# A change to a kernel

A Trainium2 kernel in Tile. Each change is traced through the code before it is run; then its result is given, and at the end why.

## The inputs

From the reference program:

~~~python
D_MODEL = 1024
BATCH = 1
SEQ = 256
DEPTH = 2
HEAD_DIM = 64
N_A_LAYERS = DEPTH // 2
N_B_LAYERS = DEPTH - N_A_LAYERS
DIFF_HEADS = D_MODEL // (2 * HEAD_DIM)
DIL_GROUPS = ((128, 1), (512, 4), (2048, 16))
N_GROUPS = len(DIL_GROUPS)
DIL_HEADS = D_MODEL // HEAD_DIM
D_FF = 4 * D_MODEL
ROPE_THETA = 10000.0
BLOCK = 128
LAM_STD = 0.1
EPS = 1e-6
kernel_name = 'yoco_diffattn_dilated_hybrid'
_drawn_inputs = setup_inputs
def setup_inputs(seed: int = 0) -> dict:
    key = jax.random.key(seed)
    ks = jax.random.split(key, 21)
    f32 = jnp.float32
    nA, nB, G, D = N_A_LAYERS, N_B_LAYERS, N_GROUPS, HEAD_DIM
    def w(k, shape, fan_in):
        return jax.random.normal(k, shape, f32) * (fan_in ** -0.5)
    def gain(k, shape):
        return 1.0 + 0.02 * jax.random.normal(k, shape, f32)
    return {
        'x': jax.random.normal(ks[0], (BATCH, SEQ, D_MODEL), f32),
        'a_norm': gain(ks[1], (nA, D_MODEL)),
        'a_w_qkv': w(ks[2], (nA, D_MODEL, 3 * D_MODEL), D_MODEL),
        'a_q_gain': gain(ks[3], (nA, D)),
        'a_k_gain': gain(ks[4], (nA, D)),
        'a_lam_q1': LAM_STD * jax.random.normal(ks[5], (nA, D), f32),
        'a_lam_k1': LAM_STD * jax.random.normal(ks[6], (nA, D), f32),
        'a_lam_q2': LAM_STD * jax.random.normal(ks[7], (nA, D), f32),
        'a_lam_k2': LAM_STD * jax.random.normal(ks[8], (nA, D), f32),
        'a_sub_gain': gain(ks[9], (nA, 2 * D)),
        'a_w_o': w(ks[10], (nA, D_MODEL, D_MODEL), D_MODEL),
        'kv_norm': gain(ks[11], (D_MODEL,)),
        'kv_w': w(ks[12], (D_MODEL, 2 * G * DIL_HEADS * D), D_MODEL),
        'kv_k_gain': gain(ks[13], (G, D)),
        'b_norm': gain(ks[14], (nB, D_MODEL)),
        'b_w_q': w(ks[15], (nB, D_MODEL, G * DIL_HEADS * D), D_MODEL),
        'b_q_gain': gain(ks[16], (nB, G, D)),
        'b_w_o': w(ks[17], (nB, DIL_HEADS * D, D_MODEL), DIL_HEADS * D),
        'm_norm': gain(ks[18], (DEPTH, D_MODEL)),
        'm_w_up': w(ks[19], (DEPTH, D_MODEL, D_FF), D_MODEL),
        'm_w_down': w(ks[20], (DEPTH, D_FF, D_MODEL), D_FF),
    }
def setup_inputs(seed=0):
    import zlib
    import numpy as np
    out = dict(_drawn_inputs(seed))
    spreads = {}
    factors = {'a_q_gain': 3.164,
     'a_k_gain': 4.032,
     'a_lam_q1': 8.0,
     'a_sub_gain': 3.535,
     'kv_norm': 8.0,
     'kv_k_gain': 8.0,
     'b_norm': 8.0,
     'b_q_gain': 8.0,
     'm_norm': 2.679}
    for name, (base, spread) in spreads.items():
        noise = np.random.default_rng([zlib.crc32(name.encode()), seed]).standard_normal(out[name].shape)
        drawn = base * np.exp(spread * noise) if base else spread * noise
        out[name] = __import__('jax').numpy.asarray(drawn.astype(out[name].dtype))
    for name, factor in factors.items():
        out[name] = (out[name] * factor).astype(out[name].dtype)
    return out
~~~

## The kernel

This version passes the check below.

~~~python
import math
from contextlib import ExitStack
import numpy as np
import concourse.bass as bass
import concourse.tile as tile
from concourse import mybir
from concourse._compat import with_exitstack
F32 = mybir.dt.float32
F32R = mybir.dt.float32r
AF = mybir.ActivationFunctionType
ALU = mybir.AluOpType
AX = mybir.AxisListType
P = 128
S = 256
NT = S // P
DM = 1024
KT = DM // P
HD = 64
NH = DM // HD
HP = NH // 2
G = 3
DILATION = (1, 4, 16)
SPAN = 128
DFF = 4 * DM
FC = 256
NFC = DFF // FC
EPS = 1e-6
NEG = -1.0e30
LAM_INIT = 0.8 - 0.6 * math.exp(-0.3 * 0)
WSLOT = 2048
ORDER = np.arange(S).reshape(HD, 2, 2).transpose(1, 0, 2).reshape(S)
WAIT_A = (2, 2, 4, 2, 3)
WAIT_B = (2, 2, 2, 2, 2, 3)
SUB = ((2, 0, 1), (3, 4, 5))
class Weights:
    def __init__(self, nc, pool, chunks, raws, halves):
        self.nc, self.pool, self.chunks, self.raws, self.halves = nc, pool, chunks, raws, halves
        self.raw, self.parts = {}, {}
        self.half = 0
        self.done = 0
        self.dma = 0
    def fetch_part(self, c, i):
        src, n = self.chunks[c]
        if i == 0:
            self.raw[c] = self.pool.tile([P, WSLOT], F32, name="raw", tag="raw")
        sl = slice(i * (n // 2), (i + 1) * (n // 2))
        self.nc.sync.dma_start(self.raw[c][:, sl], src[:, sl])
        self.dma = c + 1
    def fetch(self, stop=None):
        while self.dma < min(len(self.chunks) if stop is None else stop, self.half // 2 + self.raws):
            src, n = self.chunks[self.dma]
            t = self.pool.tile([P, WSLOT], F32, name="raw", tag="raw")
            self.nc.sync.dma_start(t[:, :n], src)
            self.raw[self.dma] = t
            self.dma += 1
    def split_half(self):
        c, i = divmod(self.half, 2)
        if c >= len(self.chunks) or self.half >= self.done + self.halves:
            return False
        hi = self.pool.tile([P, WSLOT // 2], F32R, name="whi", tag="whi", bufs=self.halves)
        lo = self.pool.tile([P, WSLOT // 2], F32R, name="wlo", tag="wlo", bufs=self.halves)
        self.parts[c, i] = hi, lo
        n = self.chunks[c][1] // 2
        raw = self.raw[c][:, i * n:(i + 1) * n]
        self.nc.scalar.activation(hi[:, :n], raw, AF.Copy)
        self.nc.vector.tensor_tensor(lo[:, :n], raw, hi[:, :n].bitcast(F32), op=ALU.subtract)
        self.half += 1
        self.fetch()
        return True
    def get(self, c, i):
        while self.half <= 2 * c + i:
            assert self.split_half()
        return self.parts[c, i]
    def release(self, c, i):
        self.done = 2 * c + i + 1
    def pump(self):
        for _ in range(2):
            if self.half < self.done + self.halves - 1:
                self.split_half()
@with_exitstack
def trunk(ctx, tc, a):
    nc = tc.nc
    const = ctx.enter_context(tc.tile_pool(name="const", bufs=1))
    wpool = ctx.enter_context(tc.tile_pool(name="wpool", bufs=3))
    hpool = ctx.enter_context(tc.tile_pool(name="hpool", bufs=1))
    small = ctx.enter_context(tc.tile_pool(name="small", bufs=6))
    wk = ctx.enter_context(tc.tile_pool(name="wk", bufs=2))
    banks = ctx.enter_context(tc.tile_pool(name="banks", bufs=8, space=bass.MemoryType.PSUM))
    def accum():
        return banks.tile([P, 512], F32, name="acc", tag="bank")
    def wps():
        return banks.tile([P, 512], F32, name="wps", tag="bank")
    chunks, at = [], {}
    def plan(key, src, n):
        at[key] = len(chunks)
        chunks.append((src, n))
    def plan_mlp(layer):
        for j in range(NFC + 1):
            if j < NFC:
                plan(("up", layer, j), a["wup"][layer, j], KT * FC)
            if j > 0:
                plan(("dn", layer, j - 1), a["wdn"][layer, j - 1], 2 * DM)
    for hd in range(KT):
        for i in range(2):
            plan(("A", hd, i), a["wA"][hd, i], 4 * 384)
    for i in range(4):
        plan(("oA", i), a["woA"][i], 2 * DM)
    plan_mlp(0)
    for hp in range(HP):
        for i in range(3):
            for j in range(2):
                plan(("B", hp, i, j), a["wB"][hp, i, j], 4 * 384)
    for i in range(4):
        plan(("oB", i), a["woB"][i], 2 * DM)
    plan_mlp(1)
    W = Weights(nc, wpool, chunks, raws=3, halves=5)
    x0 = hpool.tile([P, NT, DM], F32, name="x0", tag="hKh")
    xin = a["x"].rearrange("(t p) d -> p t d", p=P)
    ident = const.tile([P, P], F32, name="ident")
    nc.sync.dma_start(ident, a["ident"])
    gcol = const.tile([P, 5 * KT + 1], F32, name="gcol")
    nc.sync.dma_start(x0[:, :, 0:512], xin[:, :, 0:512])
    nc.sync.dma_start(gcol, a["gcol"])
    W.fetch_part(0, 0)
    nc.sync.dma_start(x0[:, :, 512:], xin[:, :, 512:])
    W.fetch_part(0, 1)
    gr = hpool.tile([P, 10, HD], F32, name="gr", tag="hKl")
    ghead = gr[:, 0:2, :]
    rope = gr[:, 2:6, :].rearrange("p (t c) d -> p t c d", t=NT)
    nc.sync.dma_start(ghead, a["ghead"][None, 0:2, :].to_broadcast([P, 2, HD]))
    nc.sync.dma_start(gr[:, 2:6, :], a["rope"][:, 0:4, :])
    W.fetch(2)
    mask = const.tile([P, 10, P], F32, name="mask")
    nc.sync.dma_start(mask, a["mask"].rearrange("p (b k) -> p b k", k=P))
    lamv = gr[:, 6:10, :].rearrange("p (a b) d -> p a b d", a=2)
    nc.sync.dma_start(lamv, a["lamv"][None, :, :, :].to_broadcast([P, 2, 2, HD]))
    W.fetch()
    x = const.tile([P, NT, DM], F32, name="x")
    half = const.tile([P, 8], F32, name="half")
    nc.gpsimd.memset(half, -0.5)
    warm = const.tile([P, 1], F32, name="warm")
    nc.scalar.activation(warm, half[:, 0:1], AF.Exp)
    tabA = hpool.tile([P, NT, 2, 4, HD], F32, name="tabA", tag="tabA")
    tabB = const.tile([P, 2, NT, 2, 5, HD], F32, name="tabB")
    def tables_A():
        for t in range(NT):
            for i in range(2):
                nc.gpsimd.tensor_tensor(
                    tabA[:, t, :, 2 * i:2 * i + 2, :], rope[:, t, :, None, :].to_broadcast([P, 2, 2, HD]),
                    ghead[:, None, i:i + 1, :].to_broadcast([P, 2, 2, HD]), op=ALU.mult)
    def tables_B(ghead, rope):
        for t in range(NT):
            for i in range(2):
                for e, g, n in ((0, 1, 2), (2, 0, 3)):
                    nc.gpsimd.tensor_tensor(
                        tabB[:, i, t, :, e:e + n, :], rope[:, t, :, None, :].to_broadcast([P, 2, n, HD]),
                        ghead[:, None, G * i + g:G * i + g + n, :].to_broadcast([P, 2, n, HD]), op=ALU.mult)
    nlam = const.tile([P, 1], F32, name="nlam")
    sgain = const.tile([P, 1], F32, name="sgain")
    def lambda_():
        lprod = wk.tile([P, 2, HD], F32, name="lprod", tag="T")
        nc.vector.tensor_tensor(lprod, lamv[:, :, 0, :], lamv[:, :, 1, :], op=ALU.mult)
        ls = const.tile([P, 4], F32, name="ls")
        nc.vector.reduce_sum(ls[:, 0:2], lprod, axis=AX.X)
        le = const.tile([P, 2], F32, name="le")
        nc.scalar.activation(le, ls[:, 0:2], AF.Exp)
        nc.vector.tensor_tensor(ls[:, 2:3], le[:, 1:2], le[:, 0:1], op=ALU.subtract)
        nc.vector.tensor_scalar(nlam, ls[:, 2:3], -LAM_INIT, None, op0=ALU.add)
        nc.vector.tensor_scalar(sgain, gcol[:, 5 * KT:5 * KT + 1], 1.0 - LAM_INIT, None, op0=ALU.mult)
    active = []
    def tick():
        W.pump()
        for ent in list(active):
            if ent[1] > 0:
                ent[1] -= 1
                continue
            try:
                ent[1] = next(ent[0]) - 1
            except StopIteration:
                active.remove(ent)
    def start(gen):
        ent = [gen, 0]
        active.append(ent)
        return ent
    def finish(ent):
        while ent in active:
            tick()
    def square_sums(ssx, x, n):
        for t in range(NT):
            junk = wk.tile([P, 768], F32, name="junk", tag="T")
            nc.scalar.activation(junk[:, :512], x[:, t, n * 512:(n + 1) * 512], AF.Square,
                                 accum_out=ssx[:, n * NT + t:n * NT + t + 1])
    def rms(ssx, name, square):
        ss = small.tile([P, 8], F32, name="ssum", tag="ssum")
        nc.vector.tensor_tensor(ss[:, :NT], ssx[:, 0:NT], ssx[:, NT:2 * NT], op=ALU.add)
        ms = small.tile([P, 8], F32, name="ms", tag="ms")
        nc.vector.tensor_scalar(ms[:, :NT], ss[:, :NT], 1.0 / DM, EPS, op0=ALU.mult, op1=ALU.add)
        r = const.tile([P, 2 * NT], F32, name=name)
        if square:
            nc.vector.reciprocal(r[:, :NT], ms[:, :NT])
        else:
            nc.gpsimd.tensor_tensor(r[:, :NT], ms[:, :NT], half[:, :NT], op=ALU.pow)
            nc.vector.tensor_scalar(r[:, NT:], ms[:, :NT], EPS, None, op0=ALU.mult)
        return [r[:, t:t + 1] for t in range(2 * NT)]
    def make_hT(x, n, outs):
        pss = []
        for q in range(2):
            ps = wps()
            for k in range(2):
                kt = 4 * n + 2 * q + k
                for t in range(NT):
                    nc.tensor.transpose(ps[:, k * S + t * P:k * S + (t + 1) * P],
                                        x[:, t, kt * P:(kt + 1) * P], ident)
            pss.append(ps)
        for gi, hi, lo in outs:
            for q in range(2):
                kts = [(k, 4 * n + 2 * q + k) for k in range(2)]
                for k, kt in kts:
                    g = gcol[:, gi * KT + kt:gi * KT + kt + 1]
                    nc.scalar.activation(hi[:, kt, :], pss[q][:, k * S:(k + 1) * S], AF.Copy, scale=g)
                for k, kt in kts:
                    g = gcol[:, gi * KT + kt:gi * KT + kt + 1]
                    nc.vector.scalar_tensor_tensor(lo[:, kt, :], pss[q][:, k * S:(k + 1) * S], g,
                                                   hi[:, kt, :].bitcast(F32), op0=ALU.mult, op1=ALU.subtract)
    def pair_tiles(tag):
        hi = hpool.tile([P, KT, S], F32R, name=f"{tag}h", tag=f"{tag}h")
        lo = hpool.tile([P, KT, S], F32R, name=f"{tag}l", tag=f"{tag}l")
        return hi, lo
    def gemm_half(pss, h, key, j, i, n):
        hh, hl = h
        wh, wl = W.get(at[(*key, j)], i)
        for t in range(NT):
            tok = slice(t * P, (t + 1) * P)
            ps = pss[t][:, :n]
            for k in range(2):
                kt = 4 * j + 2 * i + k
                c = slice(k * n, (k + 1) * n)
                nc.tensor.matmul(ps, hh[:, kt, tok], wh[:, c], start=kt == 0, stop=False)
                nc.tensor.matmul(ps, hh[:, kt, tok], wl[:, c], start=False, stop=False)
                nc.tensor.matmul(ps, hl[:, kt, tok], wh[:, c], start=False, stop=kt == KT - 1)
        W.release(at[(*key, j)], i)
    def gemm(h, key, n):
        pss = [accum() for _ in range(NT)]
        for j in range(2):
            for i in range(2):
                gemm_half(pss, h, key, j, i, n)
                if not (j == 1 and i == 1):
                    tick()
        return pss
    def windows(tab):
        return bass.AP(tensor=tab.tensor, offset=tab.offset, ap=[tab.ap[0], tab.ap[1], [2 * HD, 2], [1, 3 * HD]])
    def qk_rows(ps, nsub, eps, tab):
        n = nsub * HD
        sq = wk.tile([P, 384], F32, name="sq", tag="sq")
        nc.scalar.activation(sq[:, :n], ps[:, :n], AF.Square)
        T = wk.tile([P, 2, 384], F32, name="T", tag="T")
        nc.vector.tensor_tensor(T[:, :, :n].rearrange("p c (h d) -> p c h d", h=2),
                                ps[:, None, :n].to_broadcast([P, 2, n]).rearrange("p c (h d) -> p c h d", h=2),
                                tab, op=ALU.mult)
        ss = small.tile([P, 8], F32, name="ss", tag="ss")
        nc.vector.reduce_sum(ss[:, :nsub], sq[:, :n].rearrange("p (h d) -> p h d", d=HD), axis=AX.X)
        ms = small.tile([P, 8], F32, name="ms", tag="ms")
        nc.vector.tensor_scalar(ms[:, :nsub], ss[:, :nsub], 1.0 / HD, eps, op0=ALU.mult, op1=ALU.add)
        u = T[:, 0]
        t1 = T[:, 1, :n]
        swapped = bass.AP(tensor=t1.tensor, offset=t1.offset + HD // 2,
                          ap=[t1.ap[0], [HD, nsub], [-(HD // 2), 2], [1, HD // 2]])
        nc.gpsimd.tensor_tensor(
            u[:, :n].rearrange("p (h a d) -> p h a d", a=2, d=HD // 2),
            T[:, 0, :n].rearrange("p (h a d) -> p h a d", a=2, d=HD // 2), swapped, op=ALU.add)
        f = small.tile([P, 8], F32, name="f", tag="f")
        nc.gpsimd.tensor_tensor(f[:, :nsub], ms[:, :nsub], half[:, :nsub], op=ALU.pow)
        qn = wk.tile([P, 384], F32, name="qn", tag="qn", bufs=6)
        nc.gpsimd.tensor_tensor(
            qn[:, :n].rearrange("p (h d) -> p h d", d=HD), u[:, :n].rearrange("p (h d) -> p h d", d=HD),
            f[:, :nsub, None].to_broadcast([P, nsub, HD]), op=ALU.mult)
        return qn
    def split(out_hi, out_lo, ps):
        nc.scalar.activation(out_hi, ps, AF.Copy)
        nc.vector.tensor_tensor(out_lo, ps, out_hi.bitcast(F32), op=ALU.subtract)
    def scores(ps, qh, ql, kh, kl, rows, qs, ks):
        nc.tensor.matmul(ps, qh[rows, qs], kh[rows, ks], start=True, stop=False)
        nc.tensor.matmul(ps, qh[rows, qs], kl[rows, ks], start=False, stop=False)
        nc.tensor.matmul(ps, ql[rows, qs], kh[rows, ks], start=False, stop=True)
    def block(b):
        return slice(b * P, (b + 1) * P)
    KALL = slice(S, 2 * S)
    def masked(out, ps, m, init, mx):
        nc.vector.tensor_tensor_reduce(out, ps, m, 1.0, init, ALU.add, ALU.max, mx)
    def boundary(group, add, outs, ssx, first):
        for t in range(NT):
            group(t, 0)
            add(t, 0)
            tick()
        group(0, 1)
        add(0, 1)
        make_hT(x, 0, outs)
        square_sums(ssx, x, 0)
        group(1, 1)
        add(1, 1)
        first(0)
        make_hT(x, 1, outs)
        square_sums(ssx, x, 1)
        first(1)
    class OutProj:
        def __init__(self, key, oh, ol):
            self.key, self.oh, self.ol = key, oh, ol
            self.acc = [[accum() for _ in range(2)] for _ in range(NT)]
        def mm(self, kt, t, n):
            wh, wl = W.get(at[(self.key, kt // 2)], kt % 2)
            tok = slice(t * P, (t + 1) * P)
            c = slice(n * 512, (n + 1) * 512)
            ps = self.acc[t][n]
            nc.tensor.matmul(ps, self.oh[:, kt, tok], wh[:, c], start=kt == 0, stop=False)
            nc.tensor.matmul(ps, self.oh[:, kt, tok], wl[:, c], start=False, stop=False)
            nc.tensor.matmul(ps, self.ol[:, kt, tok], wh[:, c], start=False, stop=kt == KT - 1)
        def body(self, kt):
            for t in range(NT):
                for n in range(2):
                    self.mm(kt, t, n)
                tick()
            W.release(at[(self.key, kt // 2)], kt % 2)
        def group(self, t, n):
            for kt in range(KT - 2, KT):
                self.mm(kt, t, n)
            if t == 1 and n == 1:
                W.release(at[(self.key, 3)], 1)
        def add(self, t, n):
            xs = x[:, t, n * 512:(n + 1) * 512]
            nc.vector.tensor_tensor(xs, self.acc[t][n], xs, op=ALU.add)
    class Mlp:
        def __init__(self, layer, h):
            self.layer, self.h = layer, h
            self.ps = [None, None]
        def up_mm(self, j, f, kts):
            wh, wl = W.get(at[("up", self.layer, j)], f)
            o = self.ps[f]
            for kt in kts:
                c = slice(kt * P, (kt + 1) * P)
                nc.tensor.matmul(o, wh[:, c], self.h[0][:, kt, :], start=kt == 0, stop=False)
                nc.tensor.matmul(o, wh[:, c], self.h[1][:, kt, :], start=False, stop=False)
                nc.tensor.matmul(o, wl[:, c], self.h[0][:, kt, :], start=False, stop=kt == KT - 1)
        def relu2(self, srcs):
            rl = wk.tile([P, 512], F32, name="rl", tag="sm")
            for src, sl in srcs:
                nc.scalar.activation(rl[:, sl], src, AF.Relu)
            sq = wk.tile([P, 512], F32, name="usq", tag="T")
            nc.vector.tensor_tensor(sq, rl, rl, op=ALU.mult)
            uh = wk.tile([P, 512], F32R, name="uh", tag="ph")
            ul = wk.tile([P, 512], F32R, name="ul", tag="pl")
            split(uh, ul, sq)
            return uh, ul
        def first(self, i):
            if i == 0:
                self.ps = [wps()[:, :S], wps()[:, :S]]
            for f in range(2):
                self.up_mm(0, f, range(4 * i, 4 * i + 4))
                if i == 1:
                    W.release(at[("up", self.layer, 0)], f)
                tick()
            if i == 1:
                self.u = self.relu2([(self.ps[f], slice(f * S, (f + 1) * S)) for f in range(2)])
        def up(self, j):
            ps = wps()
            self.ps = [ps[:, f * S:(f + 1) * S] for f in range(2)]
            for f in range(2):
                self.up_mm(j, f, range(KT))
                W.release(at[("up", self.layer, j)], f)
                if f == 0:
                    tick()
            u = self.relu2([(ps, slice(0, 512))])
            tick()
            return u
        def down_mm(self, j, u, f, t, n):
            dh, dl = W.get(at[("dn", self.layer, j)], f)
            uh, ul = u
            tok = slice(f * S + t * P, f * S + (t + 1) * P)
            c = slice(n * 512, (n + 1) * 512)
            first, last = j == 0 and f == 0, j == NFC - 1 and f == 1
            ps = self.acc[t][n]
            nc.tensor.matmul(ps, uh[:, tok], dh[:, c], start=first, stop=False)
            nc.tensor.matmul(ps, uh[:, tok], dl[:, c], start=False, stop=False)
            nc.tensor.matmul(ps, ul[:, tok], dh[:, c], start=False, stop=last)
        def run(self, rr):
            self.rr = rr
            u = self.u
            self.acc = [[accum() for _ in range(2)] for _ in range(NT)]
            for j in range(1, NFC):
                nu = self.up(j)
                if j == NFC - 1:
                    self.tail = [u, nu]
                    return
                for f in range(2):
                    for t in range(NT):
                        for n in range(2):
                            self.down_mm(j - 1, u, f, t, n)
                    W.release(at[("dn", self.layer, j - 1)], f)
                    tick()
                u = nu
        def group(self, t, n):
            for i in range(2):
                for f in range(2):
                    self.down_mm(NFC - 2 + i, self.tail[i], f, t, n)
            if t == 1 and n == 1:
                W.release(at[("dn", self.layer, NFC - 1)], 1)
        def add(self, t, n):
            xs = x[:, t, n * 512:(n + 1) * 512]
            nc.vector.scalar_tensor_tensor(xs, self.acc[t][n], self.rr[t], xs, op0=ALU.mult, op1=ALU.add)
    def attn_A(hd, qr, kr, vt, oh, ol):
        yield WAIT_A[0]
        tp = wps()
        for i, (tiles, c) in enumerate(((qr, 0), (kr, P))):
            for t in range(NT):
                nc.tensor.transpose(tp[:, i * S + t * P:i * S + (t + 1) * P], tiles[t][:, c:c + P], ident)
        th = wk.tile([P, 512], F32R, name="th", tag="th")
        tl = wk.tile([P, 512], F32R, name="tl", tag="tl")
        split(th, tl, tp)
        yield WAIT_A[1]
        mx = small.tile([P, 4], F32, name="mx", tag="mx")
        den = small.tile([P, 2, 2], F32, name="den", tag="den")
        sm = wk.tile([P, 2, 3 * P], F32, name="smA", tag="sm")
        for c in range(2):
            rows = slice(c * HD, (c + 1) * HD)
            sc = wps()
            scores(sc[:, 0:S], th, tl, th, tl, rows, block(1), KALL)
            scores(sc[:, S:S + P], th, tl, th, tl, rows, block(0), slice(S, S + P))
            masked(sm[:, c, 0:S], sc[:, 0:S], mask[:, 8:10, :].rearrange("p b k -> p (b k)"),
                   -3e38, mx[:, 2 + c:3 + c])
            masked(sm[:, c, S:S + P], sc[:, S:S + P], mask[:, 9, :], -3e38, mx[:, c:c + 1])
        nm = small.tile([P, 4], F32, name="nm", tag="nm")
        nc.vector.tensor_scalar(nm, mx, -(HD ** -0.5), None, op0=ALU.mult)
        for c in range(2):
            for q, cols in ((1, slice(0, S)), (0, slice(S, S + P))):
                nc.scalar.activation(sm[:, c, cols], sm[:, c, cols], AF.Exp, bias=nm[:, 2 * q + c:2 * q + c + 1],
                                     scale=HD ** -0.5, accum_out=den[:, q, c:c + 1])
        cf = small.tile([P, 2, 2], F32, name="cf", tag="cf")
        nc.vector.reciprocal(cf[:, :, 0], den[:, :, 1])
        nc.vector.scalar_tensor_tensor(cf[:, :, 0], cf[:, :, 0], nlam, den[:, :, 0], op0=ALU.mult, op1=ALU.mult)
        nc.vector.scalar_tensor_tensor(cf[:, :, 1], den[:, :, 0], EPS, den[:, :, 0], op0=ALU.mult, op1=ALU.mult)
        for q, cols in ((1, slice(0, S)), (0, slice(S, S + P))):
            nc.vector.scalar_tensor_tensor(sm[:, 0, cols], sm[:, 1, cols], cf[:, q, 0:1], sm[:, 0, cols],
                                           op0=ALU.mult, op1=ALU.add)
        yield WAIT_A[2]
        pp = wps()
        for i in range(3):
            nc.tensor.transpose(pp[:, block(i)], sm[:, 0, block(i)], ident)
        ph = wk.tile([P, 3, P], F32R, name="phA", tag="ph")
        pl = wk.tile([P, 3, P], F32R, name="plA", tag="pl")
        with tc.high_priority(100):
            split(ph, pl, pp[:, :384].rearrange("p (b q) -> p b q", b=3))
        yield WAIT_A[3]
        po = wps()
        for q in range(2):
            o2 = po[:, q * 2 * P:(q + 1) * 2 * P]
            for j in range(q + 1):
                b = j if q else 2
                nc.tensor.matmul(o2, ph[:, b], vt[:, j], start=j == 0, stop=False)
                nc.tensor.matmul(o2, pl[:, b], vt[:, j], start=False, stop=j == q)
        pov = po.rearrange("p (q l d) -> p q l d", q=2, l=2)
        oc = wk.tile([P, 2, P], F32, name="oc", tag="sq")
        nc.scalar.activation(oc, pov[:, :, 1, :], AF.Copy)
        orow = wk.tile([P, 2, P], F32, name="orow", tag="oT")
        nc.vector.tensor_tensor(orow, pov[:, :, 0, :], oc, op=ALU.add)
        oss = small.tile([P, 2], F32, name="oss", tag="oss")
        for q in range(2):
            nc.scalar.activation(oc[:, q, :], orow[:, q, :], AF.Square, accum_out=oss[:, q:q + 1])
        ms = small.tile([P, 8], F32, name="ms", tag="ms")
        nc.vector.scalar_tensor_tensor(ms[:, :2], oss, 1.0 / P, cf[:, :, 1], op0=ALU.mult, op1=ALU.add)
        ors = small.tile([P, 2], F32, name="ors", tag="ors")
        nc.gpsimd.tensor_tensor(ors, ms[:, :2], half[:, :2], op=ALU.pow)
        for q in range(2):
            nc.scalar.activation(orow[:, q, :], orow[:, q, :], AF.Copy, scale=ors[:, q:q + 1])
        yield WAIT_A[4]
        pt = wps()
        for q in range(2):
            nc.tensor.transpose(pt[:, block(q)], orow[:, q, :], ident)
        ptv = pt[:, :S].rearrange("p (m h l) -> p h m l", h=2, l=2)
        for t in range(NT):
            o = oh[:, hd, block(t)].rearrange("p (m l) -> p m l", l=2)
            nc.scalar.activation(o, ptv[:, t], AF.Copy, scale=sgain)
            nc.vector.scalar_tensor_tensor(ol[:, hd, block(t)].rearrange("p (m l) -> p m l", l=2), ptv[:, t], sgain,
                                           o.bitcast(F32), op0=ALU.mult, op1=ALU.subtract)
    def attn_B(hp, qr, kr, vts, kd, oh, ol):
        def both(hh):
            tp = wps()
            for i, tiles in enumerate((qr, kr)):
                for t in range(NT):
                    c = 4 * hh * HD
                    nc.tensor.transpose(tp[:, i * S + t * P:i * S + (t + 1) * P], tiles[t][:, c:c + P], ident)
            q2 = wk.tile([P, 2, S], F32R, name="q2", tag="q2", bufs=1)
            nc.scalar.activation(q2[:, 0], tp[:, :S], AF.Copy)
            for g in range(2):
                rows = slice(g * HD, (g + 1) * HD)
                nc.scalar.activation(kd[rows, 0, :, g, :], tp[rows, S:].rearrange("p (b k) -> p b k", b=NT), AF.Copy)
            nc.vector.tensor_tensor(q2[:, 1], tp[:, :S], q2[:, 0].bitcast(F32), op=ALU.subtract)
            for g in range(2):
                rows = slice(g * HD, (g + 1) * HD)
                nc.vector.tensor_tensor(kd[rows, 1, :, g, :], tp[rows, S:].rearrange("p (b k) -> p b k", b=NT),
                                        kd[rows, 0, :, g, :].bitcast(F32), op=ALU.subtract)
            return q2
        yield WAIT_B[0]
        tp = wps()
        for i, tiles in enumerate((qr, kr)):
            for t in range(NT):
                nc.tensor.transpose(tp[:, i * S + t * P:i * S + (t + 1) * P], tiles[t][:, P:2 * P], ident)
        th = wk.tile([P, 512], F32R, name="th", tag="th")
        tl = wk.tile([P, 512], F32R, name="tl", tag="tl")
        split(th, tl, tp)
        q2 = both(0)
        yield WAIT_B[1]
        sms = []
        for hh in range(2):
            rows = slice(hh * HD, (hh + 1) * HD)
            mx = small.tile([P, 2], F32, name="mx", tag="mx")
            den = small.tile([P, 2], F32, name="den", tag="den")
            sm = wk.tile([P, 2, 4 * P], F32, name="sm", tag="sm")
            for b in range(2):
                sc = wps()
                scores(sc[:, 0:S], th, tl, th, tl, rows, block(b), KALL)
                s2 = sc[:, S:]
                nc.tensor.matmul(s2, q2[:, 0, block(b)], kd[:, 0, b].rearrange("p g k -> p (g k)"),
                                 start=True, stop=False)
                nc.tensor.matmul(s2, q2[:, 0, block(b)], kd[:, 1, b].rearrange("p g k -> p (g k)"),
                                 start=False, stop=False)
                nc.tensor.matmul(s2, q2[:, 1, block(b)], kd[:, 0, b].rearrange("p g k -> p (g k)"),
                                 start=False, stop=True)
                masked(sm[:, b, :], sc, mask[:, 4 * b:4 * b + 4, :].rearrange("p b k -> p (b k)"),
                       -3e38, mx[:, b:b + 1])
            if hh == 0:
                q2 = both(1)
            nm = small.tile([P, 2], F32, name="nm", tag="nm")
            nc.vector.tensor_scalar(nm, mx, -(HD ** -0.5), None, op0=ALU.mult)
            for b in range(2):
                nc.scalar.activation(sm[:, b, :], sm[:, b, :], AF.Exp, bias=nm[:, b:b + 1], scale=HD ** -0.5,
                                     accum_out=den[:, b:b + 1])
            rd = small.tile([P, 2], F32, name="rd", tag="rd")
            nc.vector.reciprocal(rd, den)
            for b in range(2):
                nc.scalar.activation(sm[:, b, :], sm[:, b, :], AF.Copy, scale=rd[:, b:b + 1])
            sms.append(sm)
            yield WAIT_B[2 + hh]
        oT = wk.tile([P, S], F32, name="oT", tag="oT")
        for hh in range(2):
            rows = slice(hh * HD, (hh + 1) * HD)
            ph = wk.tile([P, 2, 4, P], F32R, name="ph", tag="ph")
            pl = wk.tile([P, 2, 4, P], F32R, name="pl", tag="pl")
            for b in range(2):
                pp = wps()
                for i in range(4):
                    nc.tensor.transpose(pp[:, block(i)], sms[hh][:, b, block(i)], ident)
                with tc.high_priority(100):
                    split(ph[:, b], pl[:, b], pp.rearrange("p (i q) -> p i q", i=4))
            yield WAIT_B[4 + hh]
            po = wps()
            pv = po[:, :S].rearrange("p (b q) -> p b q", b=2)
            lhs = [[vts[j][:, SUB[hh][g]].rearrange("p l d -> p (l d)") for j in range(NT)] for g in range(G)]
            steps = [(pv, lhs[0][0], lambda p: p[:, :, 0, :])]
            for g in (1, 2):
                for b in range(2):
                    steps.append((po[:, block(b)], lhs[g][b], lambda p, b=b, g=g: p[:, b, 1 + g, :]))
            steps.append((pv, lhs[0][1], lambda p: p[:, :, 1, :]))
            for i, (o, l, f) in enumerate(steps):
                nc.tensor.matmul(o, l, f(ph), start=i == 0, stop=False, skip_group_check=True)
                nc.tensor.matmul(o, l, f(pl), start=False, stop=i == len(steps) - 1, skip_group_check=True)
            ot = wk.tile([P, S], F32, name="ot", tag="sq")
            nc.scalar.activation(ot[rows, :], po[HD:2 * HD, :S], AF.Copy)
            nc.vector.tensor_tensor(oT[rows, :], po[0:HD, :S], ot[rows, :], op=ALU.add)
        split(oh[:, hp, :], ol[:, hp, :], oT)
    h = pair_tiles("hT")
    ssx = small.tile([P, 4], F32, name="ssx", tag="ssx")
    make_hT(x0, 0, [(0, *h)])
    W.get(0, 0)
    make_hT(x0, 1, [(0, *h)])
    W.get(0, 1)
    square_sums(ssx, x0, 0)
    square_sums(ssx, x0, 1)
    ra = rms(ssx, "rA", False)
    tables_A()
    oh, ol = pair_tiles("oT")
    gens = []
    for hd in range(KT):
        vt = wk.tile([P, NT, 2, P], F32R, name="v", tag="v", bufs=3)
        qns = []
        pss = gemm(h, ("A", hd), 384)
        for t in range(NT):
            ps = pss[t]
            qns.append(qk_rows(ps, 4, ra[NT + t], tabA[:, t].rearrange("p c (h g) d -> p c h (g d)", h=2)))
            nc.scalar.activation(vt[:, t, 0, :], ps[:, 256:384], AF.Copy, scale=ra[t])
            nc.vector.scalar_tensor_tensor(vt[:, t, 1, :], ps[:, 256:384], ra[t],
                                           vt[:, t, 0, :].bitcast(F32), op0=ALU.mult, op1=ALU.subtract)
        tick()
        if hd == 0:
            nc.sync.dma_start(x, a["xp"].rearrange("(t p) d -> p t d", p=P))
            lambda_()
        gens.append(start(attn_A(hd, qns, qns, vt, oh, ol)))
    op = OutProj("oA", oh, ol)
    for kt in range(KT - 2):
        finish(gens[kt])
        op.body(kt)
    for kt in range(KT - 2, KT):
        finish(gens[kt])
    h = pair_tiles("hT")
    ssx = small.tile([P, 4], F32, name="ssx", tag="ssx")
    mlp = Mlp(0, h)
    boundary(op.group, op.add, [(1, *h)], ssx, mlp.first)
    gr = hpool.tile([P, 10, HD], F32, name="grB", tag="oTh")
    nc.sync.dma_start(gr[:, 0:6, :], a["ghead"][None, 2:8, :].to_broadcast([P, 6, HD]))
    nc.sync.dma_start(gr[:, 6:10, :], a["rope"][:, 4:8, :])
    tables_B(gr[:, 0:6, :], gr[:, 6:10, :].rearrange("p (t c) d -> p t c d", t=NT))
    kd = hpool.tile([P, 2, NT, 2, P], F32R, name="kd", tag="tabA")
    nc.gpsimd.memset(kd.bitcast(F32), 0.0)
    mlp.run(rms(ssx, "rM0", True))
    hq = pair_tiles("hT")
    hk = pair_tiles("hK")
    ssx = small.tile([P, 4], F32, name="ssx", tag="ssx")
    acc0 = []
    def first_B(i):
        if i == 0:
            acc0.extend([accum(), accum()])
        for j in range(2):
            gemm_half(acc0, hq, ("B", 0, 0), i, j, 384)
            if not (i == 1 and j == 1):
                tick()
    boundary(mlp.group, mlp.add, [(3, *hq), (2, *hk)], ssx, first_B)
    rb = rms(ssx, "rB", False)
    oh, ol = pair_tiles("oT")
    gens = []
    for hp in range(HP):
        rows = [[None] * NT, [None] * NT]
        vts = []
        for i, hx in ((0, hq), (1, hk), (2, hk)):
            pss = acc0 if hp == 0 and i == 0 else gemm(hx, ("B", hp, i), 384)
            for t in range(NT):
                ps = pss[t]
                if i < 2:
                    rows[i][t] = qk_rows(ps, 2 * G, rb[NT + t], windows(tabB[:, i, t]))
                else:
                    vt = wk.tile([P, 2 * G, 2, HD], F32R, name="v", tag="v", bufs=3)
                    psv = ps[:, :384].rearrange("p (g d) -> p g d", d=HD)
                    nc.scalar.activation(vt[:, :, 0, :], psv, AF.Copy, scale=rb[t])
                    nc.vector.scalar_tensor_tensor(vt[:, :, 1, :], psv, rb[t], vt[:, :, 0, :].bitcast(F32),
                                                   op0=ALU.mult, op1=ALU.subtract)
                    vts.append(vt)
            tick()
        gens.append(start(attn_B(hp, rows[0], rows[1], vts, kd, oh, ol)))
    op = OutProj("oB", oh, ol)
    for kt in range(KT - 2):
        finish(gens[kt])
        op.body(kt)
    for kt in range(KT - 2, KT):
        finish(gens[kt])
    h = pair_tiles("hT")
    ssx = small.tile([P, 4], F32, name="ssx", tag="ssx")
    mlp = Mlp(1, h)
    boundary(op.group, op.add, [(4, *h)], ssx, mlp.first)
    mlp.run(rms(ssx, "rM1", True))
    out = a["out"].rearrange("(t p) d -> p t d", p=P)
    for t in range(NT):
        for n in range(2):
            mlp.group(t, n)
            mlp.add(t, n)
            nc.sync.dma_start(out[:, t, n * 512:(n + 1) * 512], x[:, t, n * 512:(n + 1) * 512])
def _consts():
    f32 = np.float32
    inv = f32(1.0) / (f32(10000.0) ** (np.arange(0, HD, 2, dtype=f32) / f32(HD)))
    ang = np.arange(S, dtype=f32)[:, None] * inv[None, :]
    c, s = np.cos(ang), np.sin(ang)
    rope = np.stack([np.concatenate([c, c], 1), np.concatenate([s, -s], 1)], 1)
    rope = np.stack([rope.reshape(NT, P, 2, HD), rope[ORDER].reshape(NT, P, 2, HD)])
    rope = np.ascontiguousarray(rope.transpose(2, 0, 1, 3, 4)).reshape(P, 8, HD).astype(f32)
    d = ORDER[:, None] - ORDER[None, :]
    m = [np.where((d >= 0) & (d % r == 0) & (d <= SPAN * r), 0.0, NEG).astype(f32) for r in DILATION]
    tok = np.arange(S)
    causal = np.where(tok[P:, None] >= tok[None, :], 0.0, NEG).astype(f32)
    mask = []
    for b in range(NT):
        blk = slice(b * P, (b + 1) * P)
        mask += [m[0][blk], m[1][blk, blk], m[2][blk, blk]]
    mask = np.concatenate(mask + [causal], axis=1)
    return {"ident": np.eye(P, dtype=f32), "rope": rope, "mask": np.ascontiguousarray(mask)}
def _layout(i):
    a = dict(_consts())
    a["x"] = np.asarray(i["x"])[0]
    a["xp"] = a["x"][ORDER]
    def col(g):
        return np.asarray(g).reshape(KT, P).T
    a["gcol"] = np.concatenate(
        [col(i["a_norm"][0]), col(i["m_norm"][0]), col(i["kv_norm"]), col(i["b_norm"][0]), col(i["m_norm"][1]),
         np.asarray(i["a_sub_gain"][0])[:, None]], axis=1)
    a["ghead"] = np.concatenate(
        [np.asarray(i["a_q_gain"]), np.asarray(i["a_k_gain"]), np.asarray(i["b_q_gain"])[0],
         np.asarray(i["kv_k_gain"])], axis=0)
    a["lamv"] = np.stack([np.stack([i["a_lam_q1"][0], i["a_lam_k1"][0]]),
                          np.stack([i["a_lam_q2"][0], i["a_lam_k2"][0]])])
    w = np.asarray(i["a_w_qkv"])[0].reshape(2, 4, P, 3, KT, P)
    a["wA"] = w.transpose(4, 0, 2, 1, 3, 5).reshape(KT, 2, P, 4 * 384)
    def kt2(w):
        return np.asarray(w).reshape(4, 2, P, DM).transpose(0, 2, 1, 3).reshape(4, P, 2 * DM)
    a["woA"] = kt2(i["a_w_o"][0])
    a["woB"] = kt2(i["b_w_o"][0])
    def heads(w):
        w = np.asarray(w).reshape(2, 4, P, G, HP, 2, HD).transpose(4, 0, 2, 1, 5, 3, 6)
        order = sorted((SUB[h][g], h, g) for h in range(2) for g in range(G))
        return np.stack([w[:, :, :, :, h, g] for _, h, g in order], axis=4).reshape(HP, 2, P, 4 * 384)
    kv = np.asarray(i["kv_w"])
    a["wB"] = np.stack([heads(i["b_w_q"][0]), heads(kv[:, :G * DM]), heads(kv[:, G * DM:])], axis=1)
    up = np.asarray(i["m_w_up"]).reshape(2, KT, P, NFC, FC // P, P)
    a["wup"] = up.transpose(0, 3, 2, 4, 1, 5).reshape(2, NFC, P, KT * FC)
    dn = np.asarray(i["m_w_down"]).reshape(2, NFC, 2, P, DM)
    a["wdn"] = dn.transpose(0, 1, 3, 2, 4).reshape(2, NFC, P, 2 * DM)
    return {k: np.ascontiguousarray(v) for k, v in a.items()}
def kernel(**inputs):
    import concourse.bacc as bacc
    from concourse.bass_utils import run_bass_kernel_spmd
    arrays = _layout(inputs)
    nc = bacc.Bacc("TRN2", target_bir_lowering=False, num_devices=1)
    aps = {n: nc.dram_tensor(f"in_{n}", v.shape, mybir.dt.from_np(v.dtype), kind="ExternalInput").ap()
           for n, v in arrays.items()}
    aps["out"] = nc.dram_tensor("out_x", (S, DM), F32, kind="ExternalOutput").ap()
    with tile.TileContext(nc) as tc:
        trunk(tc, aps)
    r = run_bass_kernel_spmd(nc, [{f"in_{n}": v for n, v in arrays.items()}], core_ids=[0])
    out = np.empty((1, S, DM), np.float32)
    out[0, ORDER] = r.results[0]["out_x"]
    return out
~~~

## The check

Each version is built for the chip and then run in the instruction-level simulator with its race detector on. The run must end, and the outputs must be finite and agree with the reference within bounds. A version can fail by a data race, a semaphore race, a deadlock, NaN or inf, wrong values, a read of memory that it has not written, or a refusal by the build. The simulator fills memory that was never written with NaN and refuses most reads of bytes that still belong to an earlier tile. Tile gives a tile its slot at its first write; tiles of one tag take their slots in the order in which the code first writes them, while other ready work may be reordered; a deadlock over slots is found when the kernel is built.

## Change 1, to the kernel above

~~~diff
--- before.py
+++ after.py
@@ -140,15 +140,14 @@
     nc.gpsimd.memset(half, -0.5)
     warm = const.tile([P, 1], F32, name="warm")
     nc.scalar.activation(warm, half[:, 0:1], AF.Exp)
-    tabA = hpool.tile([P, NT, 2, 4, HD], F32, name="tabA", tag="tabA")
-    tabB = const.tile([P, 2, NT, 2, 5, HD], F32, name="tabB")
+    tabA = hpool.tile([P, NT, 2, 4, HD], F32, name="tabA", tag="tab")
     def tables_A():
         for t in range(NT):
             for i in range(2):
                 nc.gpsimd.tensor_tensor(
                     tabA[:, t, :, 2 * i:2 * i + 2, :], rope[:, t, :, None, :].to_broadcast([P, 2, 2, HD]),
                     ghead[:, None, i:i + 1, :].to_broadcast([P, 2, 2, HD]), op=ALU.mult)
-    def tables_B(ghead, rope):
+    def tables_B(tabB, ghead, rope):
         for t in range(NT):
             for i in range(2):
                 for e, g, n in ((0, 1, 2), (2, 0, 3)):
@@ -278,10 +277,20 @@
     def split(out_hi, out_lo, ps):
         nc.scalar.activation(out_hi, ps, AF.Copy)
         nc.vector.tensor_tensor(out_lo, ps, out_hi.bitcast(F32), op=ALU.subtract)
-    def scores(ps, qh, ql, kh, kl, rows, qs, ks):
-        nc.tensor.matmul(ps, qh[rows, qs], kh[rows, ks], start=True, stop=False)
-        nc.tensor.matmul(ps, qh[rows, qs], kl[rows, ks], start=False, stop=False)
-        nc.tensor.matmul(ps, ql[rows, qs], kh[rows, ks], start=False, stop=True)
+    HALVES = [slice(c * HD, (c + 1) * HD) for c in range(2)]
+    def scores2(pss, ts, qs, ks):
+        for i, (q, k) in enumerate(((1, 0), (0, 1), (0, 0))):
+            for rows, ps, t in zip(HALVES, pss, ts):
+                nc.tensor.matmul(ps, t[q][rows, qs], t[k][rows, ks], start=i == 0, stop=i == 2)
+    def qk_T(qr, kr, c):
+        tp = wps()
+        for i, tiles in enumerate((qr, kr)):
+            for t in range(NT):
+                nc.tensor.transpose(tp[:, i * S + t * P:i * S + (t + 1) * P], tiles[t][:, c[i]:c[i] + P], ident)
+        th = wk.tile([P, 512], F32R, name="th", tag="th", bufs=4)
+        tl = wk.tile([P, 512], F32R, name="tl", tag="tl", bufs=4)
+        split(th, tl, tp)
+        return th, tl
     def block(b):
         return slice(b * P, (b + 1) * P)
     KALL = slice(S, 2 * S)
@@ -408,22 +417,16 @@
             nc.vector.scalar_tensor_tensor(xs, self.acc[t][n], self.rr[t], xs, op0=ALU.mult, op1=ALU.add)
     def attn_A(hd, qr, kr, vt, oh, ol):
         yield WAIT_A[0]
-        tp = wps()
-        for i, (tiles, c) in enumerate(((qr, 0), (kr, P))):
-            for t in range(NT):
-                nc.tensor.transpose(tp[:, i * S + t * P:i * S + (t + 1) * P], tiles[t][:, c:c + P], ident)
-        th = wk.tile([P, 512], F32R, name="th", tag="th")
-        tl = wk.tile([P, 512], F32R, name="tl", tag="tl")
-        split(th, tl, tp)
+        T = qk_T(qr, kr, (0, P))
         yield WAIT_A[1]
         mx = small.tile([P, 4], F32, name="mx", tag="mx")
         den = small.tile([P, 2, 2], F32, name="den", tag="den")
         sm = wk.tile([P, 2, 3 * P], F32, name="smA", tag="sm")
+        scs = [wps(), wps()]
+        scores2([sc[:, 0:S] for sc in scs], (T, T), block(1), KALL)
+        scores2([sc[:, S:S + P] for sc in scs], (T, T), block(0), slice(S, S + P))
         for c in range(2):
-            rows = slice(c * HD, (c + 1) * HD)
-            sc = wps()
-            scores(sc[:, 0:S], th, tl, th, tl, rows, block(1), KALL)
-            scores(sc[:, S:S + P], th, tl, th, tl, rows, block(0), slice(S, S + P))
+            sc = scs[c]
             masked(sm[:, c, 0:S], sc[:, 0:S], mask[:, 8:10, :].rearrange("p b k -> p (b k)"),
                    -3e38, mx[:, 2 + c:3 + c])
             masked(sm[:, c, S:S + P], sc[:, S:S + P], mask[:, 9, :], -3e38, mx[:, c:c + 1])
@@ -480,56 +483,28 @@
             nc.scalar.activation(o, ptv[:, t], AF.Copy, scale=sgain)
             nc.vector.scalar_tensor_tensor(ol[:, hd, block(t)].rearrange("p (m l) -> p m l", l=2), ptv[:, t], sgain,
                                            o.bitcast(F32), op0=ALU.mult, op1=ALU.subtract)
-    def attn_B(hp, qr, kr, vts, kd, oh, ol):
-        def both(hh):
-            tp = wps()
-            for i, tiles in enumerate((qr, kr)):
-                for t in range(NT):
-                    c = 4 * hh * HD
-                    nc.tensor.transpose(tp[:, i * S + t * P:i * S + (t + 1) * P], tiles[t][:, c:c + P], ident)
-            q2 = wk.tile([P, 2, S], F32R, name="q2", tag="q2", bufs=1)
-            nc.scalar.activation(q2[:, 0], tp[:, :S], AF.Copy)
-            for g in range(2):
-                rows = slice(g * HD, (g + 1) * HD)
-                nc.scalar.activation(kd[rows, 0, :, g, :], tp[rows, S:].rearrange("p (b k) -> p b k", b=NT), AF.Copy)
-            nc.vector.tensor_tensor(q2[:, 1], tp[:, :S], q2[:, 0].bitcast(F32), op=ALU.subtract)
-            for g in range(2):
-                rows = slice(g * HD, (g + 1) * HD)
-                nc.vector.tensor_tensor(kd[rows, 1, :, g, :], tp[rows, S:].rearrange("p (b k) -> p b k", b=NT),
-                                        kd[rows, 0, :, g, :].bitcast(F32), op=ALU.subtract)
-            return q2
+    def attn_B(hp, qr, kr, vts, oh, ol):
         yield WAIT_B[0]
-        tp = wps()
-        for i, tiles in enumerate((qr, kr)):
-            for t in range(NT):
-                nc.tensor.transpose(tp[:, i * S + t * P:i * S + (t + 1) * P], tiles[t][:, P:2 * P], ident)
-        th = wk.tile([P, 512], F32R, name="th", tag="th")
-        tl = wk.tile([P, 512], F32R, name="tl", tag="tl")
-        split(th, tl, tp)
-        q2 = both(0)
+        T0, T1, T2 = [qk_T(qr, kr, (c, c)) for c in (P, 0, 2 * P)]
         yield WAIT_B[1]
-        sms = []
+        mxs = [small.tile([P, 2], F32, name="mx", tag="mx") for _ in range(2)]
+        sms = [wk.tile([P, 2, 4 * P], F32, name="sm", tag="sm") for _ in range(2)]
+        for b in range(2):
+            own = slice(S + b * P, S + (b + 1) * P)
+            scs = [wps(), wps()]
+            g1, g2 = slice(S, S + P), slice(S + P, S + 2 * P)
+            scores2([sc[:, 0:S] for sc in scs], (T0, T0), block(b), KALL)
+            scores2([scs[0][:, g1], scs[1][:, g2]], (T1, T2), block(b), own)
+            scores2([scs[1][:, g1], scs[0][:, g2]], (T2, T1), block(b), own)
+            for hh in range(2):
+                masked(sms[hh][:, b, :], scs[hh], mask[:, 4 * b:4 * b + 4, :].rearrange("p b k -> p (b k)"),
+                       -3e38, mxs[hh][:, b:b + 1])
+            yield WAIT_B[2 + b]
         for hh in range(2):
-            rows = slice(hh * HD, (hh + 1) * HD)
-            mx = small.tile([P, 2], F32, name="mx", tag="mx")
+            sm = sms[hh]
             den = small.tile([P, 2], F32, name="den", tag="den")
-            sm = wk.tile([P, 2, 4 * P], F32, name="sm", tag="sm")
-            for b in range(2):
-                sc = wps()
-                scores(sc[:, 0:S], th, tl, th, tl, rows, block(b), KALL)
-                s2 = sc[:, S:]
-                nc.tensor.matmul(s2, q2[:, 0, block(b)], kd[:, 0, b].rearrange("p g k -> p (g k)"),
-                                 start=True, stop=False)
-                nc.tensor.matmul(s2, q2[:, 0, block(b)], kd[:, 1, b].rearrange("p g k -> p (g k)"),
-                                 start=False, stop=False)
-                nc.tensor.matmul(s2, q2[:, 1, block(b)], kd[:, 0, b].rearrange("p g k -> p (g k)"),
-                                 start=False, stop=True)
-                masked(sm[:, b, :], sc, mask[:, 4 * b:4 * b + 4, :].rearrange("p b k -> p (b k)"),
-                       -3e38, mx[:, b:b + 1])
-            if hh == 0:
-                q2 = both(1)
             nm = small.tile([P, 2], F32, name="nm", tag="nm")
-            nc.vector.tensor_scalar(nm, mx, -(HD ** -0.5), None, op0=ALU.mult)
+            nc.vector.tensor_scalar(nm, mxs[hh], -(HD ** -0.5), None, op0=ALU.mult)
             for b in range(2):
                 nc.scalar.activation(sm[:, b, :], sm[:, b, :], AF.Exp, bias=nm[:, b:b + 1], scale=HD ** -0.5,
                                      accum_out=den[:, b:b + 1])
@@ -537,8 +512,7 @@
             nc.vector.reciprocal(rd, den)
             for b in range(2):
                 nc.scalar.activation(sm[:, b, :], sm[:, b, :], AF.Copy, scale=rd[:, b:b + 1])
-            sms.append(sm)
-            yield WAIT_B[2 + hh]
+        yield WAIT_B[2]
         oT = wk.tile([P, S], F32, name="oT", tag="oT")
         for hh in range(2):
             rows = slice(hh * HD, (hh + 1) * HD)
@@ -606,9 +580,8 @@
     gr = hpool.tile([P, 10, HD], F32, name="grB", tag="oTh")
     nc.sync.dma_start(gr[:, 0:6, :], a["ghead"][None, 2:8, :].to_broadcast([P, 6, HD]))
     nc.sync.dma_start(gr[:, 6:10, :], a["rope"][:, 4:8, :])
-    tables_B(gr[:, 0:6, :], gr[:, 6:10, :].rearrange("p (t c) d -> p t c d", t=NT))
-    kd = hpool.tile([P, 2, NT, 2, P], F32R, name="kd", tag="tabA")
-    nc.gpsimd.memset(kd.bitcast(F32), 0.0)
+    tabB = hpool.tile([P, 2, NT, 2, 5, HD], F32, name="tabB", tag="tab")
+    tables_B(tabB, gr[:, 0:6, :], gr[:, 6:10, :].rearrange("p (t c) d -> p t c d", t=NT))
     mlp.run(rms(ssx, "rM0", True))
     hq = pair_tiles("hT")
     hk = pair_tiles("hK")
@@ -642,7 +615,7 @@
                                                    op0=ALU.mult, op1=ALU.subtract)
                     vts.append(vt)
             tick()
-        gens.append(start(attn_B(hp, rows[0], rows[1], vts, kd, oh, ol)))
+        gens.append(start(attn_B(hp, rows[0], rows[1], vts, oh, ol)))
     op = OutProj("oB", oh, ol)
     for kt in range(KT - 2):
         finish(gens[kt])
~~~

### Trace

1. The diff, hunk by hunk.
- Hunk 1: `tabA` moves to tag "tab"; `tabB` leaves `const`; `tables_B` takes `tabB` as an argument.
- Hunk 2: `scores` becomes `scores2`, which alternates partitions 0-63 and 64-127 over two PSUM outputs. New `qk_T` transposes, splits, and uses tags "th"/"tl" with `bufs=4`.
- Hunk 3: `attn_A` calls `qk_T`, holds two score banks at once, and issues all matmuls before `masked`.
- Hunk 4: `attn_B` loses `both`, `q2`, `kd`. It makes three `qk_T` pairs, writes both `sm` tiles per `b`, and calls `scores2` three times per `b`.
- Hunk 5: the softmax of both heads runs in one stage; the generator has one more yield.
- Hunks 6, 7: `tabB` is made in `hpool` under tag "tab"; the `kd` memset and argument go.

2. Tag "tab", one slot. `tabA` is last read by `qk_rows` of hd 7. `tabB` is first written in `tables_B`, after the first `boundary`. Those readers are traced earlier and need nothing from `tabB`. The loops `(0, 1, 2), (2, 0, 3)` fill entries 0-4 for each i and t, so `windows(tabB[:, i, t])` reads written bytes.

3. SBUF change per partition. Freed: `tabB` in `const` 10240 B, tag "tabA" 4096 B, `q2` 2048 B, 16384 B in all. Added: tag "tab" 10240 B, two more slots each of "th" and "tl" at 2048 B, 8192 B, 18432 B in all. Growth is 2048 B, small; the sum is skipped.

4. Terms of `scores2`. With `t = (th, tl)` the pairs (1,0), (0,1), (0,0) give ql·kh, qh·kl, qh·kh, the three old terms. `start=i == 0` opens each output and `stop=i == 2` ends it. Operands are F32R SBUF slices starting at partition 0 or 64, as legal tile rows.

5. Columns in `attn_B`. `SUB = ((2, 0, 1), (3, 4, 5))` orders the six 64-column slots as h0g1, h0g2, h0g0, h1g0, h1g1, h1g2. T0 (c=128) holds h0g0 and h1g0, T1 (c=0) holds h0g1 and h0g2, T2 (c=256) holds h1g1 and h1g2.
- Call 2: rows 0-63 of T1 (h0g1) go to `scs[0][:, g1]`; rows 64-127 of T2 (h1g2) go to `scs[1][:, g2]`.
- Call 3: rows 0-63 of T2 (h1g1) go to `scs[1][:, g1]`; rows 64-127 of T1 (h0g2) go to `scs[0][:, g2]`.
- `own` is columns 256-383 for b=0 and 384-511 for b=1, the keys of block b. The mask order `m[0], m[1], m[2]` matches columns 0-255, 256-383, 384-511. All 512 columns are written; the values agree.

6. Written-bits. Do two groups stay open in one bank? In each call the two outputs lie in different tiles. A later call's `start` clears the bank's bits only after the earlier group's three matmuls were issued. The Trainium skill, "PSUM — Partial Sum Buffer", states that this clears bits and leaves data. Nothing accumulates onto the finished columns afterwards.

7. Row tiles in `attn_A`. Both calls zip `HALVES` with `scs` in order, so `scs[0]` only receives rows 0-63 and `scs[1]` only rows 64-127. Each bank sees one row tile.

8. Row tiles in `attn_B`, written as (rows, bank), b=0.
- Call 1: (0-63, scs0), (64-127, scs1), three times.
- Call 2: the same pattern, ending with (0-63, scs0 g1), (64-127, scs1 g2).
- Call 3 opens with (0-63, scs1 g1), then (64-127, scs0 g2).
The last matmul of call 2 writes bank scs1 from rows 64-127, and the very next TensorE matmul writes bank scs1 from rows 0-63. Bank scs0 likewise gets rows 0-63 and then rows 64-127. All outputs span 128 partitions, so the quadrants coincide.

9. Does anything keep these writes apart? No `yield`, no `masked` and no other engine's instruction lies between calls 2 and 3. The columns g1 and g2 are disjoint, so there is no data dependency, and two TensorE instructions under Tile have queue order only. The Trainium skill, "TensorE: Matmul & The Clock Gate", states that matmuls start and end in program order but that those on distinct row groups run concurrently, starting about 4 ns apart. The Trainium skill, "PSUM — Partial Sum Buffer", states that different row tiles must not access one bank at the same time, that software has to synchronise them, and that disjoint columns still collide. This is a PSUM bank conflict, on every hp and b, first at hp 0, b 0. The old code wrote the upper half of `sc` with full 128-row matmuls against the zero-padded `kd`, which is the arrangement removed.

10. Slots in program order. Ticks: each `gemm` plus its loop gives 4, so hp has 12. A yield of n resumes n ticks later. With `start` after tick s: s+1 first yield; s+3 `qk_T` ×3; s+5 b=0; s+7 b=1; s+9 softmax; s+11 hh=0 transposes; s+13 PV of hh 0 and hh=1 transposes; s+16 PV of hh 1 and end. The next generator starts at s+12.
- "th"/"tl", 4 slots: three tiles written at s+3, last read at s+7; the next three come at s+15. Free.
- "sm", 2 slots: both first written at s+5, last read at s+13; the next pair at s+17. Free.
- "qn", 6 slots: four tiles per hp, read at s+3; the next are written at about s+4 and s+8. Free.
- "v", 3 slots: the tiles of hp are last read at s+16. The next hp's two are written just before tick s+12. The first takes the third slot. The second needs the slot of hp's `vts[0]`, whose last reader is traced at s+16.

11. Follow the "v" slot. In the old timing the stages fell at s+3, s+5, s+7, s+9, s+11, s+14, so the last read at s+14 also came after that write. The change lengthens the gap. The waiting write holds the accumulator bank `pss[1]` until hp's PV ends. New work traced between them: the PV of hh 0 and transposes at s+13, `qk_T` of hp+1 at s+15, gemm halves of hp+2, the PV at s+16. Banks first written in that span: `po`, `pp` ×2, two accumulators, three `tp`, `po`. Only the stalled bank stays held; the others are evacuated by readers that do not need the new `vt`. ScalarE and VectorE can take that ready work, since other ready work may be reordered. "ph"/"pl" tiles of hh 0 and 1 fill two slots and are released by their PV. The PV needs no later `v` tile, so no cycle forms.

12. `mx`, `den`, `nm` have 6 slots in `small`, with two live per generator. At the tail, `OutProj` holds 4 banks and the stages use up to 3 `tp` or 2 `scs`, each freed by its own readers; 8 banks suffice.

13. Weighing. Values, initialisation and slots close. Space grows 2048 B and a refusal there is a lesser possibility. The fault of steps 8 and 9 occurs on every schedule: adjacent matmuls from different row tiles write the same bank at the seam of the second and third `scores2` calls in `attn_B`, with no semaphore between them. The forecast is a PSUM bank conflict reported as a data race.

Verdict before the run: it fails with a data race (chance of passing: 30 in 100).

### Result

The version failed with a data race.

~~~text
PsumBankConflict: PSUM bank conflict (core 0): PE WRITE(wps_3938) and the earlier PE WRITE(wps_3938) both use PSUM bank 4, partitions 0-31, and nothing orders them: the earlier instruction is PE instruction #2124 and engine PE is only synchronized with PE instructions through #2088. PSUM collision: two Tensor Engine matmuls from different row tiles (stationary operands at SBUF partitions 64 and 0, tiling mode 64x128) write the same PSUM bank quadrant (partitions 0-127 and 0-127) without ordering. The PE array runs different row tiles of one tiling mode concurrently; on trn2 this is NRT error 1004 (PSUM_COLLISION) at 4 or more fp32 columns per matmul and silently wrong sums at 1-2 columns.
Prior Instruction I-3950 :  PE Matmult out=[dt.float32@wps_3938_set+384:[[512, 128], [1, 128]]] in=[dt.float32r@th_3867_set+33024:[[512, 64], [1, 128]], dt.float32r@th_3867_set+32768:[[512, 64], [1, 128]]] start_tensor_calc=False stop_tensor_calc=True tile_size=(64, 128) tile_position=(64, 0) 
Current Instruction I-3951 :  PE Matmult out=[dt.float32@wps_3938_set+256:[[512, 128], [1, 128]]] in=[dt.float32r@th_3867_set+256:[[512, 64], [1, 128]], dt.float32r@tl_3868_set:[[512, 64], [1, 128]]] start_tensor_calc=True stop_tensor_calc=False tile_size=(64, 128) tile_position=(0, 0) 
~~~

## Trying a fix

Steps 8 and 9 found it: #2124 (stationary partition 64, `wps_3938` column 384) closes call 2, and I-3951 (partition 0, column 256) opens call 3, in bank 4. Each bank needs one row tile, so `SUB`, the gain table and both calls must put head 0 low, head 1 high.

~~~diff
--- before.py
+++ after.py
@@ -32,5 +32,5 @@
 WAIT_A = (2, 2, 4, 2, 3)
 WAIT_B = (2, 2, 2, 2, 2, 3)
-SUB = ((2, 0, 1), (3, 4, 5))
+SUB = ((2, 0, 4), (3, 1, 5))
 class Weights:
     def __init__(self, nc, pool, chunks, raws, halves):
@@ -151,8 +151,8 @@
         for t in range(NT):
             for i in range(2):
-                for e, g, n in ((0, 1, 2), (2, 0, 3)):
+                for e, g, n in ((0, 1, 2), (2, 0, 1), (3, 2, 2)):
                     nc.gpsimd.tensor_tensor(
                         tabB[:, i, t, :, e:e + n, :], rope[:, t, :, None, :].to_broadcast([P, 2, n, HD]),
-                        ghead[:, None, G * i + g:G * i + g + n, :].to_broadcast([P, 2, n, HD]), op=ALU.mult)
+                        ghead[:, None, G * i + g:G * i + g + 1, :].to_broadcast([P, 2, n, HD]), op=ALU.mult)
     nlam = const.tile([P, 1], F32, name="nlam")
     sgain = const.tile([P, 1], F32, name="sgain")
@@ -495,6 +495,6 @@
             g1, g2 = slice(S, S + P), slice(S + P, S + 2 * P)
             scores2([sc[:, 0:S] for sc in scs], (T0, T0), block(b), KALL)
-            scores2([scs[0][:, g1], scs[1][:, g2]], (T1, T2), block(b), own)
-            scores2([scs[1][:, g1], scs[0][:, g2]], (T2, T1), block(b), own)
+            scores2([sc[:, g1] for sc in scs], (T1, T1), block(b), own)
+            scores2([sc[:, g2] for sc in scs], (T2, T2), block(b), own)
             for hh in range(2):
                 masked(sms[hh][:, b, :], scs[hh], mask[:, 4 * b:4 * b + 4, :].rearrange("p b k -> p (b k)"),
~~~

`scs[0]` now receives only rows 0-63 and `scs[1]` only rows 64-127. The slots carry groups 1, 1, 0, 0, 2, 2; table entries 1, 1, 0, 2, 2 match through windows 0-2 and 2-4. `heads` and the PV follow `SUB`, so weights and values agree. No tile is added, and the build already passed. The remaining risk is a fault later than hp 0 that the early stop hid, mainly in the reworked slots; it looks small. Chance of passing: 90 in 100.

The patched version passed the check.

The pass confirms that the patched version ends with agreeing values and no bank conflict at any hp or b; it was not run on a chip. The patch cures the fault: it adds no wait and gives up no part of the change, the alternation of row tiles included. "must put head 0 low, head 1 high" is too strong: banks could also be kept apart by row tile, with split `masked` calls. "Each bank needs one row tile" is too strict as well: a bank may take both row tiles when software orders their writes. `attn_A` needs no mending.

## Why change 1 failed

The rule comes from the Trainium skill, "PSUM — Partial Sum Buffer": different row tiles may not write one bank × quadrant at once, and software must order them. Before the change, each `sc` of `attn_B` took 64-row matmuls of one row tile, and its upper half full 128-row matmuls against the zero-padded `kd`. A chip would be harmed too: at 128 columns that page gives error 1004 (not run).

The trace in hindsight. Steps 8 and 9 decided it, and they hold: they named the seam between calls 2 and 3 and the bank of `scs[1]`.

Step 11 rested on the scheduler taking other ready work while the `vt` write waits for a "v" slot, and step 3 skipped the SBUF total. The first run already settled both: it got past the build, where slot deadlocks and lack of space are found. Step 10 gives every hp 12 ticks, but hp 0 has 9, because its first gemm runs inside `boundary`; no generator of `attn_B` is active then, so the stage times counted from `start` stand. The message confirms the columns of b=0 in "first at hp 0, b 0" but does not name hp. The trace named no second fault, and the pass of the patched version shows that the first one hid none from this check.

To carry over. When a change interleaves matmuls from different row tiles, such as rows 0-63 and rows 64-127, list the row tile and PSUM tile of each matmul in issue order, across the seams between calls. Check that no bank × quadrant receives writes from two row tiles of one tiling mode without synchronisation, even at disjoint columns.
